# A change to a kernel

A Trainium2 kernel in Tile. Each change is traced through the code before it is run; then its result is given, and at the end why.

## The inputs

From the reference program:

~~~python
D_MODEL = 1024
BATCH = 1
SEQ = 512
DEPTH = 1
ATTN_HEADS = 8
ATTN_HEAD_DIM = 64
ATTN_V_DIM = 2 * ATTN_HEAD_DIM
Q_BLOCK = 128
NUM_BUCKETS = 32
MAX_DISTANCE = 128
SSM_EXPAND = 2
SSM_D_INNER = SSM_EXPAND * D_MODEL
SSM_HEAD_DIM = 64
SSM_HEADS = SSM_D_INNER // SSM_HEAD_DIM
SSM_GROUPS = 4
SSM_HEADS_PER_GROUP = SSM_HEADS // SSM_GROUPS
SSM_STATE = 128
SSM_CONV = 4
SSM_CHUNK = 128
D_FF = 2816
FFN_CONV = 3
RMS_EPS = 1e-6
SUBLN_EPS = 1e-5
Q_COLS = ATTN_HEADS * 2 * ATTN_HEAD_DIM
K_COLS = ATTN_HEADS * 2 * ATTN_HEAD_DIM
V_COLS = ATTN_HEADS * ATTN_V_DIM
Z_COLS = SSM_D_INNER
BC_COLS = SSM_GROUPS * SSM_STATE
XBC_COLS = SSM_D_INNER + 2 * BC_COLS
DT_COLS = SSM_HEADS
GATE_COLS = 2 * D_MODEL
IN_COLS = Q_COLS + K_COLS + V_COLS + Z_COLS + XBC_COLS + DT_COLS + GATE_COLS
kernel_name = "hybrid_diffattn_mamba2_gated_convffn"
~~~

The reference program's inputs, by name, type and shape:

~~~text
x: float32 [1, 512, 1024]
rel_bias: float32 [32, 8]
norm_mix_g: float32 [1, 1024]
w_in: float32 [1, 1024, 10272]
q_norm_g: float32 [1, 64]
k_norm_g: float32 [1, 64]
lambda_q1: float32 [1, 64]
lambda_k1: float32 [1, 64]
lambda_q2: float32 [1, 64]
lambda_k2: float32 [1, 64]
attn_subln_g: float32 [1, 128]
conv_ssm_w: float32 [1, 4, 3072]
conv_ssm_b: float32 [1, 3072]
dt_bias: float32 [1, 32]
a_log: float32 [1, 32]
d_skip: float32 [1, 32]
ssm_norm_g: float32 [1, 2048]
w_proj_attn: float32 [1, 1024, 1024]
w_proj_ssm: float32 [1, 2048, 1024]
w_out: float32 [1, 1024, 1024]
norm_ffn_g: float32 [1, 1024]
w_up: float32 [1, 1024, 5632]
conv_ffn_w: float32 [1, 3, 5632]
conv_ffn_b: float32 [1, 5632]
w_down: float32 [1, 2816, 1024]
~~~

## The kernel

This version passes the check below. Parts that the changes do not touch are left out, as marked.

~~~python
import math
from contextlib import ExitStack
import numpy as np
import concourse.bass as bass
import concourse.tile as tile
from concourse import mybir
from concourse._compat import with_exitstack
F32 = mybir.dt.float32
F32R = mybir.dt.float32r
I32 = mybir.dt.int32
AF = mybir.ActivationFunctionType
ALU = mybir.AluOpType
AX = mybir.AxisListType
PSUM = bass.MemoryType.PSUM
DRAM = bass.MemoryType.DRAM
P = 128
S = 512
D = 1024
NK = 8
NCH = 4
NG = 4
HPG = 8
NH = 8
DFF_T = 22
NEG = -1.0e30
LAM_INIT = 0.8 - 0.6 * math.exp(-0.3 * 0)
C_G1 = 0
C_CW = C_G1 + 8
C_CB = C_CW + 96
C_G2 = C_CB + 24
C_FW = C_G2 + 8
C_FB = C_FW + 132
C_SG = C_FB + 44
C_QG = C_SG + 1
C_KG = C_QG + 1
C_N = C_KG + 1
class Weights:
    def __init__(self, tc, ctx, ws, ahead):
        self.nc, self.tc, self.ws, self.ahead = tc.nc, tc, ws, ahead
        self.raw = ctx.enter_context(tc.tile_pool(name="wraw", bufs=3))
        self.parts = ctx.enter_context(tc.tile_pool(name="wparts", bufs=4))
        self.at = 0
    def next(self):
        nc = self.nc
        with self.tc.high_priority(offset=self.ahead):
            raw = self.raw.tile([P, 1024], F32, name="wr")
            nc.sync.dma_start(out=raw, in_=self.ws[self.at])
            hi = self.parts.tile([P, 1024], F32R, name="wh")
            nc.scalar.copy(out=hi, in_=raw)
            lo = self.parts.tile([P, 1024], F32R, name="wl")
            nc.vector.tensor_sub(out=lo, in0=raw, in1=hi.bitcast(F32))
        self.at += 1
        return hi, lo
@with_exitstack
def block_kernel(ctx, tc, xt, ws, cols, heads, lams, dskip, ssmg, relb, ident_d, ut_d, onehot_d, mline_d, out):
    nc = tc.nc
    V, A, G, T = nc.vector, nc.scalar, nc.gpsimd, nc.tensor
    const = ctx.enter_context(tc.tile_pool(name="const", bufs=1))
    small = ctx.enter_context(tc.tile_pool(name="small", bufs=4))
    dram = ctx.enter_context(tc.tile_pool(name="scratch", bufs=1, space=DRAM))
    mm = ctx.enter_context(tc.tile_pool(name="mm", bufs=3, space=PSUM))
    tpp = ctx.enter_context(tc.tile_pool(name="tpp", bufs=2, space=PSUM))
    sm_ctx = ExitStack()
    sm = sm_ctx.enter_context(tc.tile_pool(name="sm", bufs=3, space=PSUM, reuse_waits="tile"))
    def cst(name, shape, src):
        t = const.tile(shape, F32, name=name)
        nc.sync.dma_start(out=t, in_=src)
        return t
    def rsqrt(v, out_t, n, scale=None):
        it = small.tile([P, 16], I32, name="rsi")[:, :n]
        y = small.tile([P, 16], F32, name="rsy")[:, :n]
        t = small.tile([P, 16], F32, name="rst")[:, :n]
        V.tensor_scalar(out=it, in0=v.bitcast(I32), scalar1=1, scalar2=None, op0=ALU.logical_shift_right)
        V.tensor_scalar(out=y.bitcast(I32), in0=it, scalar1=-1, scalar2=0x5F3759DF, op0=ALU.mult, op1=ALU.add)
        for step in range(3):
            V.scalar_tensor_tensor(out=t, in0=y, scalar=-0.5, in1=y, op0=ALU.mult, op1=ALU.mult)
            V.tensor_mul(out=t, in0=t, in1=v)
            V.scalar_tensor_tensor(out=out_t if step == 2 else y, in0=t, scalar=1.5, in1=y, op0=ALU.add, op1=ALU.mult)
    ident = const.tile([P, P], F32, name="ident")
    ones = const.tile([P, P], F32, name="ones")
    pc = const.tile([P, C_N], F32, name="pc")
    W = Weights(tc, ctx, ws, 600)
    xg_ctx = ExitStack()
    xg_pool = xg_ctx.enter_context(tc.tile_pool(name="xg", bufs=1))
    xH = [xg_pool.tile([P, S], F32R, name=f"xH{k}") for k in range(NK)]
    xL = [xg_pool.tile([P, S], F32R, name=f"xL{k}") for k in range(NK)]
    nc.sync.dma_start(out=pc, in_=cols)
    V.memset(ones, 1.0)
    def row_scale(ssq, col, bc):
        ps = tpp.tile([P, S], F32, name="tp")
        for t in range(4):
            T.matmul(ps[:, t:t + 1], lhsT=ssq[:, t * P:(t + 1) * P], rhs=ones[:, 0:1], start=True, stop=True)
        v = small.tile([P, 4], F32, name="rsv")
        V.tensor_scalar(out=v, in0=ps[:, 0:4], scalar1=1.0 / D, scalar2=1e-6, op0=ALU.mult, op1=ALU.add)
        rsqrt(v, col, 4)
        pb = tpp.tile([P, S], F32, name="tp")
        for t in range(4):
            dg = small.tile([P, P], F32, name="diag")
            V.tensor_scalar(out=dg, in0=ident, scalar1=col[:, t:t + 1], scalar2=None, op0=ALU.mult)
            T.matmul(pb[:, t * P:(t + 1) * P], lhsT=ones, rhs=dg, start=True, stop=True)
        A.copy(out=bc, in_=pb)
    r_col = const.tile([P, 4], F32, name="r_col")
    rh_col = const.tile([P, 4], F32, name="rh_col")
    r_bc = const.tile([P, S], F32, name="r_bc")
    with tc.tile_pool(name="x0", bufs=1, side="right", reuse_waits="tile") as x0:
        ssq = x0.tile([P, S], F32, name="ssq")
        prev = None
        for k in range(NK):
            xk = x0.tile([P, S], F32, name=f"x{k}")
            nc.sync.dma_start(out=xk, in_=xt[:, k])
            if k == 1:
                nc.sync.dma_start(out=ident, in_=ident_d)
            A.activation(out=xH[k], in_=xk, func=AF.Identity, scale=pc[:, C_G1 + k:C_G1 + k + 1], bias=0.0)
            V.scalar_tensor_tensor(out=xL[k], in0=xk, scalar=pc[:, C_G1 + k:C_G1 + k + 1], in1=xH[k].bitcast(F32),
                                   op0=ALU.mult, op1=ALU.subtract)
            sq = x0.tile([P, S], F32, name="sq", bufs=3)
            A.activation(out=sq, in_=xk, func=AF.Square)
            if prev is None:
                prev = sq
            else:
                G.tensor_add(out=ssq, in0=prev, in1=sq)
                prev = ssq
        row_scale(ssq, r_col, r_bc)
    V.tensor_scalar(out=rh_col, in0=r_col, scalar1=0.5, scalar2=None, op0=ALU.mult)
    ut = cst("ut", [P, P], ut_d)
    hd = cst("hd", [32, 2], heads)
    dsk = cst("dsk", [P, 32], dskip.partition_broadcast(P))
    hw = const.tile([P, 120], F32, name="hw")
    V.tensor_scalar(out=hw, in0=pc[:, C_CW:C_CW + 120], scalar1=0.5, scalar2=None, op0=ALU.mult)
    def ctile(get, n, rH, rL):
        ps = mm.tile([P, S], F32, name="mm")
        for k in range(n):
            h, l = get(k)
            T.matmul(ps, lhsT=h, rhs=rH(k), start=(k == 0), stop=False)
            T.matmul(ps, lhsT=h, rhs=rL(k), start=False, stop=False)
            T.matmul(ps, lhsT=l, rhs=rH(k), start=False, stop=(k == n - 1))
        return ps
    def in_ctile():
        h, l = W.next()
        return ctile(lambda k: (h[:, k * P:(k + 1) * P], l[:, k * P:(k + 1) * P]), NK,
                     lambda k: xH[k], lambda k: xL[k])
    def in_block(done):
        u = [W.next() for _ in range(2)]
        for t in range(4):
            ps = mm.tile([P, S], F32, name="mm")[:, :256]
            for k in range(NK):
                h, l = (w[:, (k % 4) * 256:(k % 4 + 1) * 256] for w in u[k // 4])
                sl = slice(t * P, (t + 1) * P)
                T.matmul(ps, lhsT=xH[k][:, sl], rhs=h, start=(k == 0), stop=False)
                T.matmul(ps, lhsT=xH[k][:, sl], rhs=l, start=False, stop=False)
                T.matmul(ps, lhsT=xL[k][:, sl], rhs=h, start=False, stop=(k == NK - 1))
            done(t, ps)
    qcol = const.tile([P, 4, NCH, 32], F32, name="qcol")
    etot = const.tile([P, 32, NCH], F32, name="etot")
    cum_d = dram.tile([NG, NCH, HPG, P], F32, name="cum_d")
    etot_d = dram.tile([32, NCH], F32, name="etot_d")
    ps_dt = in_ctile()
    with tc.tile_pool(name="dtp", bufs=1, side="right", reuse_waits="tile") as dp:
        def rt(name):
            return dp.tile([32, S], F32, name=name)
        nega = dp.tile([32, 1], F32, name="nega")
        tmp, ab, e, u = rt("tmp"), rt("ab"), rt("e"), rt("u")
        dtr, adt, cum, ecum, dtw = rt("dtr"), rt("adt"), rt("cum"), rt("ecum"), rt("dtw")
        one_r = rt("one_r")
        G.memset(one_r, 1.0)
        V.tensor_mul(out=tmp, in0=ps_dt[0:32, :], in1=r_bc[0:32, :])
        A.activation(out=ab, in_=tmp, func=AF.Abs, bias=hd[:, 0:1], scale=1.0)
        A.activation(out=e, in_=ab, func=AF.Exp, scale=-1.0)
        V.tensor_scalar(out=u, in0=e, scalar1=1.0, scalar2=None, op0=ALU.add)
        A.activation(out=ab, in_=u, func=AF.Ln)
        V.scalar_tensor_tensor(out=u, in0=u, scalar=-1.0, in1=e, op0=ALU.add, op1=ALU.subtract)
        V.tensor_sub(out=ab, in0=ab, in1=u)
        V.tensor_scalar(out=tmp, in0=tmp, scalar1=hd[:, 0:1], scalar2=0.0, op0=ALU.add, op1=ALU.max)
        V.tensor_add(out=dtr, in0=tmp, in1=ab)
        A.activation(out=nega, in_=hd[:, 1:2], func=AF.Exp)
        V.tensor_scalar(out=adt, in0=dtr, scalar1=nega[:, 0:1], scalar2=-1.0, op0=ALU.mult, op1=ALU.mult)
        for c in range(NCH):
            sl = slice(c * P, (c + 1) * P)
            V.tensor_tensor_scan(out=cum[:, sl], data0=one_r[:, sl], data1=adt[:, sl], initial=0.0,
                                 op0=ALU.mult, op1=ALU.add)
        for g in range(NG):
            nc.sync.dma_start(out=cum_d[g].rearrange("c h l -> h c l"),
                              in_=cum[g * HPG:(g + 1) * HPG, :].rearrange("h (c l) -> h c l", c=NCH))
        A.activation(out=ecum, in_=cum, func=AF.Exp)
        for c in range(NCH):
            sl = slice(c * P, (c + 1) * P)
            A.activation(out=dtw[:, sl], in_=cum[:, sl], func=AF.Exp, scale=-1.0, bias=cum[:, c * P + P - 1:c * P + P])
        V.tensor_mul(out=dtw, in0=dtw, in1=dtr)
        nc.sync.dma_start(out=etot_d, in_=ecum.rearrange("h (c l) -> h c l", c=NCH)[:, :, P - 1])
        nc.sync.dma_start(out=etot, in_=etot_d.partition_broadcast(P))
        pq = sm.tile([P, S], F32, name="sm")
        for i, src in enumerate((dtr, cum, ecum, dtw)):
            for c in range(NCH):
                o = (i * NCH + c) * 32
                T.transpose(out=pq[:, o:o + 32], in_=src[:, c * P:(c + 1) * P], identity=ident[0:32, 0:32])
        A.copy(out=qcol.rearrange("p a c h -> p (a c h)"), in_=pq)
    c01 = const.tile([P, 2], F32, name="c01")
    gqk = const.tile([P, 1], F32, name="gqk")
    bias_d = dram.tile([P, NH, 256], F32, name="bias_d")
    line_d = dram.tile([NH, 384], F32, name="line_d")
    with tc.tile_pool(name="attb", bufs=1, side="right", reuse_waits="tile") as bp:
        rb = bp.tile([32, NH], F32, name="rb")
        nc.sync.dma_start(out=rb, in_=relb)
        rb31 = bp.tile([32, NH], F32, name="rb31")
        nc.sync.dma_start(out=rb31, in_=relb[31].partition_broadcast(32))
        oh = bp.tile([32, 384], F32, name="oh")
        nc.sync.dma_start(out=oh, in_=onehot_d)
        ml = bp.tile([NH, 384], F32, name="ml")
        nc.sync.dma_start(out=ml, in_=mline_d)
        V.tensor_sub(out=rb, in0=rb, in1=rb31)
        pl = sm.tile([P, S], F32, name="sm")
        T.matmul(pl[0:NH, 0:384], lhsT=rb, rhs=oh, start=True, stop=True)
        V.tensor_add(out=ml, in0=ml, in1=pl[0:NH, 0:384])
        nc.sync.dma_start(out=line_d, in_=ml)
        t0 = bp.tile([P, NH, 256], F32, name="t0")
        nc.sync.dma_start(out=t0, in_=bass.AP(tensor=line_d.tensor, offset=line_d.offset,
                                              ap=[[1, P], [384, NH], [1, 256]]))
        rev = bass.AP(tensor=t0.tensor, offset=t0.offset + 255, ap=[list(t0.ap[0]), [256, NH], [-1, 256]])
        tr = bp.tile([P, NH, 256], F32, name="tr")
        V.tensor_copy(out=tr, in_=rev)
        nc.sync.dma_start(out=bias_d, in_=tr)
        lm = bp.tile([P, 4, 64], F32, name="lm")
        nc.sync.dma_start(out=lm, in_=lams.partition_broadcast(P))
        lp = bp.tile([P, 2, 64], F32, name="lp")
        V.tensor_mul(out=lp, in0=lm[:, 0::2, :], in1=lm[:, 1::2, :])
        ls = bp.tile([P, 2], F32, name="ls")
        V.tensor_reduce(out=ls, in_=lp, axis=AX.X, op=ALU.add)
        A.activation(out=ls, in_=ls, func=AF.Exp)
        V.memset(c01[:, 0:1], 1.0)
        V.scalar_tensor_tensor(out=c01[:, 1:2], in0=ls[:, 1:2], scalar=-LAM_INIT, in1=ls[:, 0:1],
                               op0=ALU.add, op1=ALU.subtract)
        V.scalar_tensor_tensor(out=gqk, in0=pc[:, C_QG:C_QG + 1], scalar=0.125, in1=pc[:, C_KG:C_KG + 1],
                               op0=ALU.mult, op1=ALU.mult)
    mid_ctx = ExitStack()
    accp = mid_ctx.enter_context(tc.tile_pool(name="accp", bufs=1, side="right", reuse_waits="tile"))
    acc = [accp.tile([P, S], F32, name=f"acc{c}") for c in range(8)]
    ssd_ctx = ExitStack()
    sp = ssd_ctx.enter_context(tc.tile_pool(name="ssd", bufs=2, side="right", reuse_waits="tile"))
    def bch(colt, q, c, g):
        return colt[:, q, c, g * HPG:(g + 1) * HPG].unsqueeze(2).to_broadcast([P, HPG, 64])
    def conv_tile(ct, dst):
        ps = in_ctile()
        raw = sp.tile([P, S + 3], F32, name="raw")
        G.memset(raw[:, 0:3], 0.0)
        V.tensor_mul(out=raw[:, 3:], in0=ps, in1=r_bc)
        w = [hw[:, ct * 4 + j:ct * 4 + j + 1] for j in range(4)]
        A.activation(out=dst, in_=raw[:, 3:], func=AF.Identity, scale=w[3], bias=hw[:, 96 + ct:97 + ct])
        for j in (2, 1, 0):
            V.scalar_tensor_tensor(out=dst, in0=raw[:, j:j + S], scalar=w[j], in1=dst, op0=ALU.mult, op1=ALU.add)
        A.activation(out=raw[:, 0:S], in_=dst, func=AF.Tanh)
        V.scalar_tensor_tensor(out=dst, in0=raw[:, 0:S], scalar=1.0, in1=dst, op0=ALU.add, op1=ALU.mult)
    def ssd_in(g):
        st = {}
        todo = []
        def to_tokens(src, dst):
            tp = mm.tile([P, S], F32, name="mm")
            for c in range(NCH):
                T.transpose(out=tp[:, c * P:(c + 1) * P], in_=src[:, c * P:(c + 1) * P], identity=ident)
            for c in range(NCH):
                A.copy(out=dst(c), in_=tp[:, c * P:(c + 1) * P])
        def later(n):
            while len(todo) > n:
                to_tokens(*todo.pop(0))
        st["B"] = sp.tile([P, S], F32, name="Bc")
        conv_tile(16 + g, st["B"])
        st["C"] = sp.tile([P, S], F32, name="Cc")
        conv_tile(20 + g, st["C"])
        st["Bt"] = sp.tile([P, NCH, P], F32, name="Bt")
        todo.append((st["B"], lambda c: st["Bt"][:, c]))
        st["x"] = [sp.tile([P, S], F32, name="xtok", bufs=6) for _ in range(NCH)]
        for j in range(4):
            xc = sp.tile([P, S], F32, name="xc", bufs=3)
            conv_tile(4 * g + j, xc)
            later(1)
            todo.append((xc, lambda c, j=j: st["x"][c][:, j * P:(j + 1) * P]))
        st["z"] = [sp.tile([P, S], F32, name="sz", bufs=5) for _ in range(4)]
        for b in range(2):
            def done(t, ps):
                zs = st["z"][t][:, b * 256:(b + 1) * 256]
                zt = sp.tile([P, 256], F32, name="zt")
                A.activation(out=zs, in_=ps, func=AF.Copy, scale=rh_col[:, t:t + 1])
                A.activation(out=zt, in_=ps, func=AF.Tanh, scale=rh_col[:, t:t + 1])
                V.scalar_tensor_tensor(out=zs, in0=zt, scalar=1.0, in1=zs, op0=ALU.add, op1=ALU.mult)
                if b == 0 and t in (1, 3):
                    later(1 if t == 1 else 0)
            in_block(done)
        st["gb"] = sp.tile([P, S], F32, name="gb")
        nc.sync.dma_start(out=st["gb"], in_=ssmg[g].partition_broadcast(P))
        return st
    def ssd_core(g, st):
        yH = sp.tile([P, 4, S], F32R, name="yH", bufs=1)
        yL = sp.tile([P, 4, S], F32R, name="yL", bufs=1)
        h3 = lambda t: t.rearrange("p (h d) -> p h d", h=HPG)
        def pre(c):
            cs = slice(c * P, (c + 1) * P)
            xk = st["x"][c]
            dec = sp.tile([P, HPG, P], F32, name="dec", bufs=3)
            nc.sync.dma_start(out=dec, in_=cum_d[g, c].partition_broadcast(P))
            for h in range(HPG):
                V.tensor_scalar(out=dec[:, h], in0=dec[:, h], scalar1=qcol[:, 1, c, g * HPG + h:g * HPG + h + 1],
                                scalar2=0.0, op0=ALU.subtract, op1=ALU.min)
            A.activation(out=dec, in_=dec, func=AF.Exp)
            pcb = sm.tile([P, S], F32, name="sm")[:, :P]
            T.matmul(pcb, lhsT=st["B"][:, cs], rhs=st["C"][:, cs], start=True, stop=True)
            cb = sp.tile([P, P], F32, name="cb")
            V.tensor_mul(out=cb, in0=pcb, in1=ut)
            V.tensor_mul(out=dec, in0=dec, in1=cb.unsqueeze(1).to_broadcast([P, HPG, P]))
            xdt = sp.tile([P, S], F32, name="xdt")
            V.tensor_mul(out=h3(xdt), in0=h3(xk), in1=bch(qcol, 0, c, g))
            xw = None
            if c < NCH - 1:
                xw = sp.tile([P, S], F32, name="xw")
                G.tensor_mul(out=h3(xw), in0=h3(xk), in1=bch(qcol, 3, c, g))
            t1 = sp.tile([P, S], F32, name="t1")
            G.tensor_mul(out=h3(t1), in0=h3(xk),
                         in1=dsk[:, g * HPG:(g + 1) * HPG].unsqueeze(2).to_broadcast([P, HPG, 64]))
            return dec, xdt, xw, t1
        state = None
        nxt = pre(0)
        for c in range(NCH):
            cs = slice(c * P, (c + 1) * P)
            dec, xdt, xw, t1 = nxt
            if c > 0:
                yo = sm.tile([P, S], F32, name="sm")
                T.matmul(yo, lhsT=st["C"][:, cs], rhs=state, start=True, stop=True)
                t2 = sp.tile([P, S], F32, name="t2", bufs=1)
                V.tensor_mul(out=h3(t2), in0=h3(yo), in1=bch(qcol, 2, c, g))
                G.tensor_add(out=t1, in0=t1, in1=t2)
            if c < NCH - 1:
                pst = sm.tile([P, S], F32, name="sm")
                T.matmul(pst, lhsT=st["Bt"][:, c], rhs=xw, start=True, stop=True)
                ns = sp.tile([P, S], F32, name="state")
                if c == 0:
                    A.copy(out=ns, in_=pst)
                else:
                    G.tensor_mul(out=h3(ns), in0=h3(state),
                                 in1=etot[:, g * HPG:(g + 1) * HPG, c:c + 1].to_broadcast([P, HPG, 64]))
                    V.tensor_add(out=ns, in0=ns, in1=pst)
                state = ns
                nxt = pre(c + 1)
            yd = sm.tile([P, S], F32, name="sm")
            for h in range(HPG):
                T.matmul(yd[:, h * 64:(h + 1) * 64], lhsT=dec[:, h], rhs=xdt[:, h * 64:(h + 1) * 64],
                         start=True, stop=True)
            y = sp.tile([P, S], F32, name="y")
            V.tensor_add(out=y, in0=t1, in1=yd)
            V.tensor_mul(out=y, in0=y, in1=st["z"][c])
            ss = small.tile([P, 1], F32, name="ss")
            A.activation(out=t1, in_=y, func=AF.Square, accum_out=ss)
            v = small.tile([P, 1], F32, name="ssv")
            V.tensor_scalar(out=v, in0=ss, scalar1=1.0 / S, scalar2=1e-5, op0=ALU.mult, op1=ALU.add)
            rs = small.tile([P, 1], F32, name="ssr")
            rsqrt(v, rs, 1)
            V.scalar_tensor_tensor(out=y, in0=y, scalar=rs[:, 0:1], in1=st["gb"], op0=ALU.mult, op1=ALU.mult)
            tp = tpp.tile([P, S], F32, name="tp")
            for j in range(4):
                T.transpose(out=tp[:, j * P:(j + 1) * P], in_=y[:, j * P:(j + 1) * P], identity=ident)
            tp3 = tp.rearrange("p (j l) -> p j l", j=4)
            A.copy(out=yH[:, :, cs], in_=tp3)
            V.tensor_sub(out=yL[:, :, cs], in0=tp3, in1=yH[:, :, cs].bitcast(F32))
        return yH, yL
    def ssd_proj(g, yH, yL):
        for q in range(4):
            h, l = W.next()
            for i in range(2):
                c = 2 * q + i
                ps = ctile(lambda k: (h[:, (i * 4 + k) * P:(i * 4 + k + 1) * P], l[:, (i * 4 + k) * P:(i * 4 + k + 1) * P]),
                           4, lambda k: yH[:, k, :], lambda k: yL[:, k, :])
                if g == 0:
                    A.copy(out=acc[c], in_=ps)
                else:
                    V.tensor_add(out=acc[c], in0=acc[c], in1=ps)
    st = ssd_in(0)
    prev = None
    for g in range(NG):
        ys = ssd_core(g, st)
        if prev is not None:
            ssd_proj(g - 1, *prev)
        prev = ys
        if g + 1 < NG:
            st = ssd_in(g + 1)
    ssd_proj(NG - 1, *prev)
    ssd_ctx.close()
    ya_pool = mid_ctx.enter_context(tc.tile_pool(name="ya", bufs=1, side="right", reuse_waits="tile"))
    yaH = [ya_pool.tile([P, S], F32R, name=f"yaH{h}") for h in range(NH)]
    yaL = [ya_pool.tile([P, S], F32R, name=f"yaL{h}") for h in range(NH)]
    gp = mid_ctx.enter_context(tc.tile_pool(name="gt", bufs=1, side="right", reuse_waits="tile"))
    att_ctx = ExitStack()
    ap = att_ctx.enter_context(tc.tile_pool(name="att", bufs=2, side="right", reuse_waits="tile"))
    bias = ap.tile([P, NH, 256], F32, name="bias", bufs=1)
    nc.sync.dma_start(out=bias, in_=bias_d)
    def att_in():
        st = {}
        for nm in ("q", "k"):
            raw = ap.tile([P, 4, 4, 64], F32, name="qk", bufs=4)
            ss = ap.tile([P, 16], F32, name="qkss")
            def done(t, ps):
                A.copy(out=raw[:, t].rearrange("p a d -> p (a d)"), in_=ps)
                sq = ap.tile([P, 4, 64], F32, name="qksq")
                A.activation(out=sq.rearrange("p a d -> p (a d)"), in_=ps, func=AF.Square, scale=r_col[:, t:t + 1])
                V.tensor_reduce(out=ss[:, t * 4:(t + 1) * 4], in_=sq, axis=AX.X, op=ALU.add)
            in_block(done)
            v = small.tile([P, 16], F32, name="qkv")
            V.tensor_scalar(out=v, in0=ss, scalar1=1.0 / 64, scalar2=1e-6, op0=ALU.mult, op1=ALU.add)
            rr = small.tile([P, 16], F32, name="qkr")
            rsqrt(v, rr, 16)
            V.tensor_mul(out=rr.rearrange("p (t a) -> p t a", t=4), in0=rr.rearrange("p (t a) -> p t a", t=4),
                         in1=r_col.unsqueeze(2).to_broadcast([P, 4, 4]))
            V.tensor_mul(out=raw.rearrange("p t a d -> p (t a) d"), in0=raw.rearrange("p t a d -> p (t a) d"),
                         in1=rr.unsqueeze(2).to_broadcast([P, 16, 64]))
            st[nm] = raw
        vt = ap.tile([P, 4, 256], F32, name="vt")
        def done(t, ps):
            A.activation(out=vt[:, t], in_=ps, func=AF.Copy, scale=r_col[:, t:t + 1])
        in_block(done)
        st["v"] = vt
        return st
    pending = []
    def drain(n):
        while len(pending) > n:
            pending.pop(0)()
    def att_head(h, st):
# ... lines 423 to 425 left out
        for nm in ("q", "k"):
            tp = tpp.tile([P, S], F32, name="tp")
            for t in range(4):
                T.transpose(out=tp[:, t * P:(t + 1) * P],
                            in_=st[nm][:, t, 2 * hh:2 * hh + 2, :].rearrange("p a d -> p (a d)"), identity=ident)
            qk[nm] = ap.tile([P, S], F32, name=nm + "T")
            if nm == "q":
                A.copy(out=qk[nm], in_=tp)
            else:
                A.activation(out=qk[nm], in_=tp, func=AF.Copy, scale=gqk[:, 0:1])
        qT, kT = qk["q"], qk["k"]
        hold = {}
        def values(i, a):
            n = (i + 1) * P
            if i == 0:
                hold["po"] = pop.tile([P, S], F32, name="po")
            po = hold["po"]
            tp = tpp.tile([P, S], F32, name="tp")
            for b in range(i + 1):
                T.transpose(out=tp[:, b * P:(b + 1) * P], in_=a[:, b * P:(b + 1) * P], identity=ident)
            aT = ap.tile([P, S], F32, name="aT")
            A.copy(out=aT[:, :n], in_=tp[:, :n])
            for b in range(i + 1):
                T.matmul(po[:, i * P:(i + 1) * P], lhsT=aT[:, b * P:(b + 1) * P], rhs=vt[:, b, hh * P:(hh + 1) * P],
                         start=(b == 0), stop=(b == i))
            if i == 3:
                norm(po)
        def norm(po):
            o = ap.tile([P, 4, P], F32, name="o")
            sq = ap.tile([P, 4, P], F32, name="osq", bufs=1)
            A.activation(out=sq.rearrange("p a d -> p (a d)"), in_=po, func=AF.Square)
            v = small.tile([P, 4], F32, name="ov")
            V.tensor_reduce(out=v, in_=sq, axis=AX.X, op=ALU.add)
            V.tensor_scalar(out=v, in0=v, scalar1=1.0 / P, scalar2=1e-5, op0=ALU.mult, op1=ALU.add)
            rr = small.tile([P, 4], F32, name="orr")
            rsqrt(v, rr, 4)
            V.tensor_scalar(out=rr, in0=rr, scalar1=1.0 - LAM_INIT, scalar2=None, op0=ALU.mult)
            V.tensor_mul(out=o, in0=po.rearrange("p (a d) -> p a d", a=4), in1=rr.unsqueeze(2).to_broadcast([P, 4, P]))
            pending.append(lambda: finish(o))
        def finish(o):
            tp = tpp.tile([P, S], F32, name="tp")
            for t in range(4):
                T.transpose(out=tp[:, t * P:(t + 1) * P], in_=o[:, t], identity=ident)
            sg = pc[:, C_SG:C_SG + 1]
            A.activation(out=yaH[h], in_=tp, func=AF.Copy, scale=sg)
            V.scalar_tensor_tensor(out=yaL[h], in0=tp, scalar=sg, in1=yaH[h].bitcast(F32),
                                   op0=ALU.mult, op1=ALU.subtract)
        for i in range(4):
            n = (i + 1) * P
            nb = min(n, 256)
            pr, nm, ss = [], small.tile([P, 2], F32, name="nm"), small.tile([P, 2], F32, name="es")
            for m in range(2):
                lg = lgp.tile([P, S], F32, name="lg")
                T.matmul(lg[:, :n], lhsT=qT[m * 64:(m + 1) * 64, i * P:(i + 1) * P], rhs=kT[m * 64:(m + 1) * 64, :n],
                         start=True, stop=True)
                V.tensor_add(out=lg[:, n - nb:n], in0=lg[:, n - nb:n], in1=bias[:, h, 256 - nb:256])
                V.tensor_reduce(out=nm[:, m:m + 1], in_=lg[:, :n], axis=AX.X, op=ALU.max, negate=True)
                p_ = ap.tile([P, S], F32, name="p", bufs=5)
                A.activation(out=p_[:, :n], in_=lg[:, :n], func=AF.Exp, bias=nm[:, m:m + 1], accum_out=ss[:, m:m + 1])
                pr.append(p_)
            V.reciprocal(out=ss, in_=ss)
            V.tensor_mul(out=ss, in0=ss, in1=c01)
            V.tensor_scalar(out=pr[1][:, :n], in0=pr[1][:, :n], scalar1=ss[:, 1:2], scalar2=None, op0=ALU.mult)
            V.scalar_tensor_tensor(out=pr[0][:, :n], in0=pr[0][:, :n], scalar=ss[:, 0:1], in1=pr[1][:, :n],
                                   op0=ALU.mult, op1=ALU.add)
            drain(1)
            pending.append(lambda i=i, a=pr[0]: values(i, a))
    sm_ctx.close()
    ps_ctx = ExitStack()
    lgp = ps_ctx.enter_context(tc.tile_pool(name="lgp", bufs=2, space=PSUM, reuse_waits="tile"))
    pop = ps_ctx.enter_context(tc.tile_pool(name="pop", bufs=1, space=PSUM, reuse_waits="tile"))
    st = att_in()
# ... lines 498 to 501 left out
        st = nst
# ... lines 503 to 506 left out
    mp = mix_ctx.enter_context(tc.tile_pool(name="mixp", bufs=1, reuse_waits="tile"))
    mH = [mp.tile([P, S], F32R, name=f"mH{c}") for c in range(8)]
    mL = [mp.tile([P, S], F32R, name=f"mL{c}") for c in range(8)]
    if True:
        for c in range(8):
            ps = in_ctile()
            gt = gp.tile([P, S], F32, name="gt", bufs=2)
# ... lines 514 to 516 left out
        for c in range(8):
            ps = in_ctile()
            gt = gp.tile([P, S], F32, name="gt", bufs=2)
# ... lines 520 to 524 left out
            m = gp.tile([P, S], F32, name="m")
            V.scalar_tensor_tensor(out=m, in0=gt, scalar=1.0, in1=pa, op0=ALU.add, op1=ALU.mult)
            V.tensor_add(out=m, in0=m, in1=acc[c])
            A.activation(out=mH[c], in_=m, func=AF.Copy, scale=0.5)
            V.scalar_tensor_tensor(out=mL[c], in0=m, scalar=0.5, in1=mH[c].bitcast(F32),
                                   op0=ALU.mult, op1=ALU.subtract)
    mid_ctx.close()
    x1p = ctx.enter_context(tc.tile_pool(name="x1p", bufs=1, side="right", reuse_waits="tile"))
    x1 = [x1p.tile([P, S], F32, name=f"x1{c}") for c in range(8)]
    hH = [x1p.tile([P, S], F32R, name=f"hH{c}") for c in range(8)]
    hL = [x1p.tile([P, S], F32R, name=f"hL{c}") for c in range(8)]
    r2_col = const.tile([P, 4], F32, name="r2_col")
    r2_bc = const.tile([P, S], F32, name="r2_bc")
    with tc.tile_pool(name="wo", bufs=2, side="right", reuse_waits="tile") as op:
        ssq = op.tile([P, S], F32, name="ssq2", bufs=1)
        prev = None
        for c in range(8):
            h, l = W.next()
            ps = ctile(lambda k: (h[:, k * P:(k + 1) * P], l[:, k * P:(k + 1) * P]), NK,
                       lambda k: mH[k], lambda k: mL[k])
            xk = op.tile([P, S], F32, name="xr")
            nc.sync.dma_start(out=xk, in_=xt[:, c])
            V.tensor_add(out=x1[c], in0=xk, in1=ps)
            g2 = pc[:, C_G2 + c:C_G2 + c + 1]
            A.activation(out=hH[c], in_=x1[c], func=AF.Copy, scale=g2)
            V.scalar_tensor_tensor(out=hL[c], in0=x1[c], scalar=g2, in1=hH[c].bitcast(F32),
                                   op0=ALU.mult, op1=ALU.subtract)
            sq = op.tile([P, S], F32, name="sq2", bufs=3)
            A.activation(out=sq, in_=x1[c], func=AF.Square)
            if prev is None:
                prev = sq
            else:
                G.tensor_add(out=ssq, in0=prev, in1=sq)
                prev = ssq
        row_scale(ssq, r2_col, r2_bc)
    mix_ctx.close()
    xg_ctx.close()
    fp = ctx.enter_context(tc.tile_pool(name="ffa", bufs=1, reuse_waits="tile"))
    aH = [fp.tile([P, S], F32R, name=f"aH{i}") for i in range(DFF_T)]
    aL = [fp.tile([P, S], F32R, name=f"aL{i}") for i in range(DFF_T)]
    ft = ctx.enter_context(tc.tile_pool(name="fft", bufs=2, side="right", reuse_waits="tile"))
    def up_tile(ct, dst):
        h, l = W.next()
        ps = ctile(lambda k: (h[:, k * P:(k + 1) * P], l[:, k * P:(k + 1) * P]), NK, lambda k: hH[k], lambda k: hL[k])
        raw = ft.tile([P, S + 2], F32, name="uraw")
        G.memset(raw[:, 0:2], 0.0)
        V.tensor_mul(out=raw[:, 2:], in0=ps, in1=r2_bc)
        w = [pc[:, C_FW + ct * 3 + j:C_FW + ct * 3 + j + 1] for j in range(3)]
        A.activation(out=dst, in_=raw[:, 2:], func=AF.Identity, scale=w[2], bias=pc[:, C_FB + ct:C_FB + ct + 1])
        for j in (1, 0):
            V.scalar_tensor_tensor(out=dst, in0=raw[:, j:j + S], scalar=w[j], in1=dst, op0=ALU.mult, op1=ALU.add)
    for i in range(DFF_T):
        ug = ft.tile([P, S], F32, name="ug")
        up_tile(i, ug)
        A.activation(out=ug, in_=ug, func=AF.Silu)
        uv = ft.tile([P, S], F32, name="uv")
        up_tile(DFF_T + i, uv)
        V.tensor_mul(out=uv, in0=uv, in1=ug)
        A.copy(out=aH[i], in_=uv)
        V.tensor_sub(out=aL[i], in0=uv, in1=aH[i].bitcast(F32))
    units = {}
    for c in range(8):
        def get(k):
            b = c * DFF_T + k
            if b // 8 not in units:
                units[b // 8] = W.next()
            return tuple(w[:, (b % 8) * P:(b % 8 + 1) * P] for w in units[b // 8])
        ps = ctile(get, DFF_T, lambda k: aH[k], lambda k: aL[k])
        V.tensor_add(out=x1[c], in0=x1[c], in1=ps)
        nc.sync.dma_start(out=out[c], in_=x1[c])
def _buckets():
    n = np.arange(-127, 257)
    nf = np.maximum(n, 1).astype(np.float32)
    large = 16 + (np.log(nf / np.float32(16)) / np.float32(math.log(8.0)) * np.float32(16)).astype(np.int32)
    b = np.where(n < 16, np.maximum(n, 0), np.minimum(large, 31))
    onehot = ((np.arange(32)[:, None] == b[None, :]) & (n >= 0)[None, :]).astype(np.float32)
    mline = np.broadcast_to(np.where(n < 0, NEG, 0.0).astype(np.float32), (NH, 384))
    return onehot, np.ascontiguousarray(mline)
def kernel(x, rel_bias, norm_mix_g, w_in, q_norm_g, k_norm_g, lambda_q1, lambda_k1, lambda_q2, lambda_k2,
# ... lines 604 to 607 left out
    def ctiles(w):
        k, c = w.shape
        return w.reshape(k // P, P, c // P, P).transpose(2, 1, 0, 3)
    def chan(w):
        return ctiles(w).reshape(-1, P, 1024)
    def tok(w):
        return w.reshape(2, 4, P, -1, 256).transpose(3, 0, 2, 1, 4).reshape(-1, P, 1024)
# ... lines 615 to 626 left out
    pa, wo, up = chan(w_proj_attn), chan(w_out), chan(w_up)
    pssm = w_proj_ssm.reshape(4, 4, P, 4, 2, P).transpose(0, 3, 2, 4, 1, 5).reshape(4, 4, P, 1024)
    dn = ctiles(w_down).transpose(0, 2, 1, 3).reshape(22, 8, P, P).transpose(0, 2, 1, 3).reshape(22, P, 1024)
    def ssd_in(g):
        return [xbc[16 + g:17 + g], xbc[20 + g:21 + g], xbc[4 * g:4 * g + 4], z_[4 * g:4 * g + 4]]
# ... lines 632 to 648 left out
    def colsof(v):
        return v.reshape(-1, P).T
    cols = np.concatenate([
# ... lines 652 to 655 left out
        colsof(attn_subln_g), colsof(np.tile(q_norm_g, 2)), colsof(np.tile(k_norm_g, 2))], axis=1)
# ... lines 657 to 673 left out
    args = [nc.dram_tensor(n, a.shape, mybir.dt.from_np(a.dtype), kind="ExternalInput").ap() for n, a in arrays.items()]
    args.append(nc.dram_tensor("out_y", (8, P, S), F32, kind="ExternalOutput").ap())
# ... lines 676 to 681 left out
~~~

## The check

Each version is built for the chip and then run in the instruction-level simulator with its race detector on. The run must end, and the outputs must be finite and agree with the reference within bounds. A version can fail by a data race, a semaphore race, a deadlock, NaN or inf, wrong values, a read of memory that it has not written, or a refusal by the build. The simulator fills memory that was never written with NaN and refuses most reads of bytes that still belong to an earlier tile. Tile gives a tile its slot at its first write; tiles of one tag take their slots in the order in which the code first writes them, while other ready work may be reordered; a deadlock over slots is found when the kernel is built. The race detector takes semaphore waits and drains, with what follows from them, as order. Queue order serves between TensorE's matmuls and transposes, except in the row-tile case below; on another engine it does not order a compute instruction's write after an earlier compute instruction's read, whatever the distance. It also counts as data races, when nothing orders them, two engines on one PSUM bank and 32-partition quadrant, reads included; two matmuls from different row tiles of one tiling mode into one bank and quadrant; and two Pool instructions in which different Q7 cores both read or both write the same 16 partitions, the cores being counted from each operand's start partition. A wait on an engine's compute instruction covers its earlier compute instructions. Most reads of SBUF or PSUM bytes last written under another tensor's name are refused, padding included.

## Change 1, to the kernel above

~~~diff
--- before.py
+++ after.py
@@ -86,41 +86,44 @@
     xL = [xg_pool.tile([P, S], F32R, name=f"xL{k}") for k in range(NK)]
     nc.sync.dma_start(out=pc, in_=cols)
     V.memset(ones, 1.0)
-    def row_scale(ssq, col, bc):
-        ps = tpp.tile([P, S], F32, name="tp")
+    def row_scale(sqs, n, col, bc, pool, alt):
+        ps = [(alt if t < 2 else tpp).tile([P, S], F32, name="sm" if t < 2 else "tp") for t in range(4)]
+        for k, sq in enumerate(sqs):
+            for t in range(4):
+                T.matmul(ps[t][:, 0:1], lhsT=sq[:, t * P:(t + 1) * P], rhs=ones[:, 0:1], start=(k == 0), stop=(k == n - 1))
+        v = small.tile([P, 4], F32, name="rsv")
         for t in range(4):
-            T.matmul(ps[:, t:t + 1], lhsT=ssq[:, t * P:(t + 1) * P], rhs=ones[:, 0:1], start=True, stop=True)
-        v = small.tile([P, 4], F32, name="rsv")
-        V.tensor_scalar(out=v, in0=ps[:, 0:4], scalar1=1.0 / D, scalar2=1e-6, op0=ALU.mult, op1=ALU.add)
+            V.tensor_scalar(out=v[:, t:t + 1], in0=ps[t][:, 0:1], scalar1=1.0 / D, scalar2=1e-6, op0=ALU.mult, op1=ALU.add)
         rsqrt(v, col, 4)
         pb = tpp.tile([P, S], F32, name="tp")
+        dg = pool.tile([P, 4, P], F32, name="diag")
         for t in range(4):
-            dg = small.tile([P, P], F32, name="diag")
-            V.tensor_scalar(out=dg, in0=ident, scalar1=col[:, t:t + 1], scalar2=None, op0=ALU.mult)
-            T.matmul(pb[:, t * P:(t + 1) * P], lhsT=ones, rhs=dg, start=True, stop=True)
+            V.tensor_scalar(out=dg[:, t], in0=ident, scalar1=col[:, t:t + 1], scalar2=None, op0=ALU.mult)
+            T.matmul(pb[:, t * P:(t + 1) * P], lhsT=ones, rhs=dg[:, t], start=True, stop=True)
         A.copy(out=bc, in_=pb)
     r_col = const.tile([P, 4], F32, name="r_col")
     rh_col = const.tile([P, 4], F32, name="rh_col")
     r_bc = const.tile([P, S], F32, name="r_bc")
+    mid_ctx = ExitStack()
     with tc.tile_pool(name="x0", bufs=1, side="right", reuse_waits="tile") as x0:
-        ssq = x0.tile([P, S], F32, name="ssq")
-        prev = None
-        for k in range(NK):
-            xk = x0.tile([P, S], F32, name=f"x{k}")
-            nc.sync.dma_start(out=xk, in_=xt[:, k])
-            if k == 1:
-                nc.sync.dma_start(out=ident, in_=ident_d)
-            A.activation(out=xH[k], in_=xk, func=AF.Identity, scale=pc[:, C_G1 + k:C_G1 + k + 1], bias=0.0)
-            V.scalar_tensor_tensor(out=xL[k], in0=xk, scalar=pc[:, C_G1 + k:C_G1 + k + 1], in1=xH[k].bitcast(F32),
-                                   op0=ALU.mult, op1=ALU.subtract)
-            sq = x0.tile([P, S], F32, name="sq", bufs=3)
-            A.activation(out=sq, in_=xk, func=AF.Square)
-            if prev is None:
-                prev = sq
-            else:
-                G.tensor_add(out=ssq, in0=prev, in1=sq)
-                prev = ssq
-        row_scale(ssq, r_col, r_bc)
+        with tc.high_priority(offset=100000):
+            xa = [x0.tile([P, 2, S], F32, name=f"x{k}") for k in range(NK // 2)]
+            for k in range(NK // 2):
+                nc.sync.dma_start(out=xa[k], in_=xt[:, 2 * k:2 * k + 2])
+            nc.sync.dma_start(out=ident, in_=ident_d)
+        def squares():
+            for k in range(NK):
+                xk = xa[k // 2][:, k % 2]
+                g1 = pc[:, C_G1 + k:C_G1 + k + 1]
+                A.activation(out=xH[k], in_=xk, func=AF.Identity, scale=g1, bias=0.0)
+                V.scalar_tensor_tensor(out=xL[k], in0=xk, scalar=g1, in1=xH[k].bitcast(F32), op0=ALU.mult, op1=ALU.subtract)
+                sq = x0.tile([P, S], F32, name="sq", bufs=4)
+                if k % 2 == 0:
+                    G.tensor_mul(out=sq, in0=xk, in1=xk)
+                else:
+                    A.activation(out=sq, in_=xk, func=AF.Square)
+                yield sq
+        row_scale(squares(), NK, r_col, r_bc, x0, sm)
     V.tensor_scalar(out=rh_col, in0=r_col, scalar1=0.5, scalar2=None, op0=ALU.mult)
     ut = cst("ut", [P, P], ut_d)
     hd = cst("hd", [32, 2], heads)
@@ -151,32 +154,32 @@
                 T.matmul(ps, lhsT=xL[k][:, sl], rhs=h, start=False, stop=(k == NK - 1))
             done(t, ps)
     qcol = const.tile([P, 4, NCH, 32], F32, name="qcol")
+    ncum = const.tile([P, NCH, 32], F32, name="ncum")
     etot = const.tile([P, 32, NCH], F32, name="etot")
     cum_d = dram.tile([NG, NCH, HPG, P], F32, name="cum_d")
     etot_d = dram.tile([32, NCH], F32, name="etot_d")
+    line_d = dram.tile([NH, 384], F32, name="line_d")
     ps_dt = in_ctile()
     with tc.tile_pool(name="dtp", bufs=1, side="right", reuse_waits="tile") as dp:
         def rt(name):
             return dp.tile([32, S], F32, name=name)
         nega = dp.tile([32, 1], F32, name="nega")
-        tmp, ab, e, u = rt("tmp"), rt("ab"), rt("e"), rt("u")
-        dtr, adt, cum, ecum, dtw = rt("dtr"), rt("adt"), rt("cum"), rt("ecum"), rt("dtw")
-        one_r = rt("one_r")
-        G.memset(one_r, 1.0)
+        tmp, ab, e, u, dtr, cum, ecum = (rt(n) for n in ("tmp", "ab", "e", "u", "dtr", "cum", "ecum"))
         V.tensor_mul(out=tmp, in0=ps_dt[0:32, :], in1=r_bc[0:32, :])
         A.activation(out=ab, in_=tmp, func=AF.Abs, bias=hd[:, 0:1], scale=1.0)
         A.activation(out=e, in_=ab, func=AF.Exp, scale=-1.0)
         V.tensor_scalar(out=u, in0=e, scalar1=1.0, scalar2=None, op0=ALU.add)
         A.activation(out=ab, in_=u, func=AF.Ln)
         V.scalar_tensor_tensor(out=u, in0=u, scalar=-1.0, in1=e, op0=ALU.add, op1=ALU.subtract)
-        V.tensor_sub(out=ab, in0=ab, in1=u)
         V.tensor_scalar(out=tmp, in0=tmp, scalar1=hd[:, 0:1], scalar2=0.0, op0=ALU.add, op1=ALU.max)
+        V.tensor_sub(out=tmp, in0=tmp, in1=u)
         V.tensor_add(out=dtr, in0=tmp, in1=ab)
         A.activation(out=nega, in_=hd[:, 1:2], func=AF.Exp)
+        adt, dtw = e, ab
         V.tensor_scalar(out=adt, in0=dtr, scalar1=nega[:, 0:1], scalar2=-1.0, op0=ALU.mult, op1=ALU.mult)
         for c in range(NCH):
             sl = slice(c * P, (c + 1) * P)
-            V.tensor_tensor_scan(out=cum[:, sl], data0=one_r[:, sl], data1=adt[:, sl], initial=0.0,
+            V.tensor_tensor_scan(out=cum[:, sl], data0=ones[0:32, :], data1=adt[:, sl], initial=0.0,
                                  op0=ALU.mult, op1=ALU.add)
         for g in range(NG):
             nc.sync.dma_start(out=cum_d[g].rearrange("c h l -> h c l"),
@@ -194,36 +197,29 @@
                 o = (i * NCH + c) * 32
                 T.transpose(out=pq[:, o:o + 32], in_=src[:, c * P:(c + 1) * P], identity=ident[0:32, 0:32])
         A.copy(out=qcol.rearrange("p a c h -> p (a c h)"), in_=pq)
+        V.tensor_scalar(out=ncum, in0=qcol[:, 1], scalar1=-1.0, scalar2=None, op0=ALU.mult)
+    accp = mid_ctx.enter_context(tc.tile_pool(name="accp", bufs=1, side="right", reuse_waits="tile"))
+    acc = [accp.tile([P, S], F32, name=f"acc{c}") for c in range(8)]
     c01 = const.tile([P, 2], F32, name="c01")
     gqk = const.tile([P, 1], F32, name="gqk")
-    bias_d = dram.tile([P, NH, 256], F32, name="bias_d")
-    line_d = dram.tile([NH, 384], F32, name="line_d")
-    with tc.tile_pool(name="attb", bufs=1, side="right", reuse_waits="tile") as bp:
-        rb = bp.tile([32, NH], F32, name="rb")
-        nc.sync.dma_start(out=rb, in_=relb)
-        rb31 = bp.tile([32, NH], F32, name="rb31")
-        nc.sync.dma_start(out=rb31, in_=relb[31].partition_broadcast(32))
-        oh = bp.tile([32, 384], F32, name="oh")
+    def att_consts(bp):
+        rb = bp.tile([32, 2 * NH], F32, name="xc", bufs=3)
+        nc.sync.dma_start(out=rb[:, :NH], in_=relb)
+        nc.sync.dma_start(out=rb[:, NH:], in_=relb[31].partition_broadcast(32))
+        oh = bp.tile([32, 384], F32, name="xdt")
         nc.sync.dma_start(out=oh, in_=onehot_d)
-        ml = bp.tile([NH, 384], F32, name="ml")
+        ml = bp.tile([NH, 384], F32, name="xw")
         nc.sync.dma_start(out=ml, in_=mline_d)
-        V.tensor_sub(out=rb, in0=rb, in1=rb31)
+        V.tensor_sub(out=rb[:, :NH], in0=rb[:, :NH], in1=rb[:, NH:])
         pl = sm.tile([P, S], F32, name="sm")
-        T.matmul(pl[0:NH, 0:384], lhsT=rb, rhs=oh, start=True, stop=True)
+        T.matmul(pl[0:NH, 0:384], lhsT=rb[:, :NH], rhs=oh, start=True, stop=True)
         V.tensor_add(out=ml, in0=ml, in1=pl[0:NH, 0:384])
         nc.sync.dma_start(out=line_d, in_=ml)
-        t0 = bp.tile([P, NH, 256], F32, name="t0")
-        nc.sync.dma_start(out=t0, in_=bass.AP(tensor=line_d.tensor, offset=line_d.offset,
-                                              ap=[[1, P], [384, NH], [1, 256]]))
-        rev = bass.AP(tensor=t0.tensor, offset=t0.offset + 255, ap=[list(t0.ap[0]), [256, NH], [-1, 256]])
-        tr = bp.tile([P, NH, 256], F32, name="tr")
-        V.tensor_copy(out=tr, in_=rev)
-        nc.sync.dma_start(out=bias_d, in_=tr)
-        lm = bp.tile([P, 4, 64], F32, name="lm")
+        lm = bp.tile([P, 4, 64], F32, name="t1")
         nc.sync.dma_start(out=lm, in_=lams.partition_broadcast(P))
-        lp = bp.tile([P, 2, 64], F32, name="lp")
+        lp = bp.tile([P, 2, 64], F32, name="y")
         V.tensor_mul(out=lp, in0=lm[:, 0::2, :], in1=lm[:, 1::2, :])
-        ls = bp.tile([P, 2], F32, name="ls")
+        ls = small.tile([P, 2], F32, name="ls")
         V.tensor_reduce(out=ls, in_=lp, axis=AX.X, op=ALU.add)
         A.activation(out=ls, in_=ls, func=AF.Exp)
         V.memset(c01[:, 0:1], 1.0)
@@ -231,9 +227,6 @@
                                op0=ALU.add, op1=ALU.subtract)
         V.scalar_tensor_tensor(out=gqk, in0=pc[:, C_QG:C_QG + 1], scalar=0.125, in1=pc[:, C_KG:C_KG + 1],
                                op0=ALU.mult, op1=ALU.mult)
-    mid_ctx = ExitStack()
-    accp = mid_ctx.enter_context(tc.tile_pool(name="accp", bufs=1, side="right", reuse_waits="tile"))
-    acc = [accp.tile([P, S], F32, name=f"acc{c}") for c in range(8)]
     ssd_ctx = ExitStack()
     sp = ssd_ctx.enter_context(tc.tile_pool(name="ssd", bufs=2, side="right", reuse_waits="tile"))
     def bch(colt, q, c, g):
@@ -297,14 +290,13 @@
             dec = sp.tile([P, HPG, P], F32, name="dec", bufs=3)
             nc.sync.dma_start(out=dec, in_=cum_d[g, c].partition_broadcast(P))
             for h in range(HPG):
-                V.tensor_scalar(out=dec[:, h], in0=dec[:, h], scalar1=qcol[:, 1, c, g * HPG + h:g * HPG + h + 1],
-                                scalar2=0.0, op0=ALU.subtract, op1=ALU.min)
-            A.activation(out=dec, in_=dec, func=AF.Exp)
+                A.activation(out=dec[:, h], in_=dec[:, h], func=AF.Exp, bias=ncum[:, c, g * HPG + h:g * HPG + h + 1])
             pcb = sm.tile([P, S], F32, name="sm")[:, :P]
             T.matmul(pcb, lhsT=st["B"][:, cs], rhs=st["C"][:, cs], start=True, stop=True)
             cb = sp.tile([P, P], F32, name="cb")
             V.tensor_mul(out=cb, in0=pcb, in1=ut)
-            V.tensor_mul(out=dec, in0=dec, in1=cb.unsqueeze(1).to_broadcast([P, HPG, P]))
+            V.scalar_tensor_tensor(out=dec, in0=dec, scalar=1.0, in1=cb.unsqueeze(1).to_broadcast([P, HPG, P]),
+                                   op0=ALU.min, op1=ALU.mult)
             xdt = sp.tile([P, S], F32, name="xdt")
             V.tensor_mul(out=h3(xdt), in0=h3(xk), in1=bch(qcol, 0, c, g))
             xw = None
@@ -344,7 +336,7 @@
                          start=True, stop=True)
             y = sp.tile([P, S], F32, name="y")
             V.tensor_add(out=y, in0=t1, in1=yd)
-            V.tensor_mul(out=y, in0=y, in1=st["z"][c])
+            G.tensor_mul(out=y, in0=y, in1=st["z"][c])
             ss = small.tile([P, 1], F32, name="ss")
             A.activation(out=t1, in_=y, func=AF.Square, accum_out=ss)
             v = small.tile([P, 1], F32, name="ssv")
@@ -379,6 +371,7 @@
         prev = ys
         if g + 1 < NG:
             st = ssd_in(g + 1)
+    att_consts(sp)
     ssd_proj(NG - 1, *prev)
     ssd_ctx.close()
     ya_pool = mid_ctx.enter_context(tc.tile_pool(name="ya", bufs=1, side="right", reuse_waits="tile"))
@@ -387,8 +380,6 @@
     gp = mid_ctx.enter_context(tc.tile_pool(name="gt", bufs=1, side="right", reuse_waits="tile"))
     att_ctx = ExitStack()
     ap = att_ctx.enter_context(tc.tile_pool(name="att", bufs=2, side="right", reuse_waits="tile"))
-    bias = ap.tile([P, NH, 256], F32, name="bias", bufs=1)
-    nc.sync.dma_start(out=bias, in_=bias_d)
     def att_in():
         st = {}
         for nm in ("q", "k"):
@@ -435,6 +426,10 @@
                 A.activation(out=qk[nm], in_=tp, func=AF.Copy, scale=gqk[:, 0:1])
         qT, kT = qk["q"], qk["k"]
         hold = {}
+        b0 = ap.tile([P, 256], F32, name="b0")
+        nc.sync.dma_start(out=b0, in_=bass.AP(tensor=line_d.tensor, offset=line_d.offset + 384 * h, ap=[[1, P], [1, 256]]))
+        bias = ap.tile([P, 256], F32, name="bias")
+        G.tensor_copy(out=bias, in_=bass.AP(tensor=b0.tensor, offset=b0.offset + 255, ap=[list(b0.ap[0]), [-1, 256]]))
         def values(i, a):
             n = (i + 1) * P
             if i == 0:
@@ -478,7 +473,7 @@
                 lg = lgp.tile([P, S], F32, name="lg")
                 T.matmul(lg[:, :n], lhsT=qT[m * 64:(m + 1) * 64, i * P:(i + 1) * P], rhs=kT[m * 64:(m + 1) * 64, :n],
                          start=True, stop=True)
-                V.tensor_add(out=lg[:, n - nb:n], in0=lg[:, n - nb:n], in1=bias[:, h, 256 - nb:256])
+                V.tensor_add(out=lg[:, n - nb:n], in0=lg[:, n - nb:n], in1=bias[:, 256 - nb:256])
                 V.tensor_reduce(out=nm[:, m:m + 1], in_=lg[:, :n], axis=AX.X, op=ALU.max, negate=True)
                 p_ = ap.tile([P, S], F32, name="p", bufs=5)
                 A.activation(out=p_[:, :n], in_=lg[:, :n], func=AF.Exp, bias=nm[:, m:m + 1], accum_out=ss[:, m:m + 1])
@@ -535,28 +530,23 @@
     hL = [x1p.tile([P, S], F32R, name=f"hL{c}") for c in range(8)]
     r2_col = const.tile([P, 4], F32, name="r2_col")
     r2_bc = const.tile([P, S], F32, name="r2_bc")
-    with tc.tile_pool(name="wo", bufs=2, side="right", reuse_waits="tile") as op:
-        ssq = op.tile([P, S], F32, name="ssq2", bufs=1)
-        prev = None
-        for c in range(8):
-            h, l = W.next()
-            ps = ctile(lambda k: (h[:, k * P:(k + 1) * P], l[:, k * P:(k + 1) * P]), NK,
-                       lambda k: mH[k], lambda k: mL[k])
-            xk = op.tile([P, S], F32, name="xr")
-            nc.sync.dma_start(out=xk, in_=xt[:, c])
-            V.tensor_add(out=x1[c], in0=xk, in1=ps)
-            g2 = pc[:, C_G2 + c:C_G2 + c + 1]
-            A.activation(out=hH[c], in_=x1[c], func=AF.Copy, scale=g2)
-            V.scalar_tensor_tensor(out=hL[c], in0=x1[c], scalar=g2, in1=hH[c].bitcast(F32),
-                                   op0=ALU.mult, op1=ALU.subtract)
-            sq = op.tile([P, S], F32, name="sq2", bufs=3)
-            A.activation(out=sq, in_=x1[c], func=AF.Square)
-            if prev is None:
-                prev = sq
-            else:
-                G.tensor_add(out=ssq, in0=prev, in1=sq)
-                prev = ssq
-        row_scale(ssq, r2_col, r2_bc)
+    with tc.tile_pool(name="rsp", bufs=2, space=PSUM, reuse_waits="tile") as rsp, tc.tile_pool(name="wo", bufs=2, side="right", reuse_waits="tile") as op:
+        def squares():
+            for c in range(8):
+                h, l = W.next()
+                ps = ctile(lambda k: (h[:, k * P:(k + 1) * P], l[:, k * P:(k + 1) * P]), NK,
+                           lambda k: mH[k], lambda k: mL[k])
+                xk = op.tile([P, S], F32, name="xr")
+                nc.sync.dma_start(out=xk, in_=xt[:, c])
+                V.tensor_add(out=x1[c], in0=xk, in1=ps)
+                g2 = pc[:, C_G2 + c:C_G2 + c + 1]
+                A.activation(out=hH[c], in_=x1[c], func=AF.Copy, scale=g2)
+                V.scalar_tensor_tensor(out=hL[c], in0=x1[c], scalar=g2, in1=hH[c].bitcast(F32),
+                                       op0=ALU.mult, op1=ALU.subtract)
+                sq = op.tile([P, S], F32, name="sq2", bufs=3)
+                A.activation(out=sq, in_=x1[c], func=AF.Square)
+                yield sq
+        row_scale(squares(), 8, r2_col, r2_bc, op, rsp)
     mix_ctx.close()
     xg_ctx.close()
     fp = ctx.enter_context(tc.tile_pool(name="ffa", bufs=1, reuse_waits="tile"))
~~~

### Trace

1. The hunks, in order.
 - `row_scale` takes a generator `sqs` and accumulates column sums in four PSUM tiles, two tagged "sm" from `alt` and two tagged "tp". `dg` becomes one [P,4,P] tile in a passed pool.
 - The x0 block loads four [P,2,S] tiles at high priority, and `sq` has 4 buffers. The even squares are on Pool.
 - The dt block adds `ncum`, makes `adt` alias `e` and `dtw` alias `ab`, and lets the scan read `ones[0:32, :]`. `line_d` is declared earlier.
 - The attb pool becomes `att_consts(sp)`, borrowing tags xc, xdt, xw, t1 and y. `bias_d` goes, and `accp` opens earlier.
 - `pre` does Exp per head with bias `ncum`, then min 1 and multiply. The `y` times z product moves to Pool.
 - Each head loads `b0` and reverses it into `bias`.
 - The wo block opens `rsp` (PSUM, 2 buffers) and yields squares.

2. `row_scale`, first call. Tiles t=0,1 take two of the three sm banks, and t=2,3 take both tp banks. At k=0 every t has `start=True`, which clears that bank's bits. At k=1..6 both flags are false, and at k=7 `stop` is true. Could one group's start clear another's bits? Each group has a bank of its own, so the Trainium skill's account of the zero region, a whole 2 KiB bank by the quadrants written, touches no neighbour. Only column 0 is read, and it is written.

3. `pb` is a third "tp" tile against two buffers. It is first written after `v` depends on all four reads. The slot of ps[2] frees when its `V.tensor_scalar` is done, and that read needs only matmuls already written. There is no cycle. `pb` gets columns 0..511 in four matmuls, each with start, and nothing accumulates across them; the copy reads all 512.

4. The generator. `for k, sq in enumerate(sqs)` emits the square k and then its four matmuls. `sq` has 4 buffers; the fifth (k=4) waits for the matmuls of k=0, which come earlier in the code. In wo `sq2` has 3, and the fourth waits on the matmuls of c=0. The `ctile` matmuls use mm and never tp, so holding both tp banks through that loop starves nothing printed there.

5. x0 loads. `xt[:, k]` gave [P,S], so `xt[:, 2 * k:2 * k + 2]` is [P,2,S], matching `xa[k]`. k=0 reads xa[0][:,0], k=5 reads xa[2][:,1], k=7 reads xa[3][:,1]. `ident` is loaded before `dg` reads it. The high-priority DMAs write fresh tiles and wait on nothing. `G.tensor_mul` on Pool has SBUF operands starting at partition 0, which is legal, and each core stays in its own 16 partitions.

6. dt block. Before: ab = ln(u) - corr, dtr = tmp + ab. After: tmp = max(..) - corr, dtr = tmp + ab. The sum is the same up to rounding. Does `adt` overwrite a live `e`? The last read of e is the `u` correction, before it in the code, and Tile tracks the write after read. `ab` is last read by the dtr add, then overwritten through `dtw` by the four Exp calls. The transposes read dtr, cum, ecum and dtw, none of them aliased to another. In the scan, `ones[0:32, :]` is [32,128] and `adt[:, sl]` is [32,128]; shapes agree, and the memset of ones wrote the bytes.

7. `ncum` is [P,4,32] = minus qcol[:,1], written whole before any `pre`. The index `[:, c, g*8+h]` reaches 3,31 at most. dec[s,h,l] = exp(cum_l - cum_s). For l >= s this is at most 1 apart from rounding. For l < s it was clamped before the exponential and is now clamped after it. Can it overflow? The exponent is the decay summed over up to 127 steps; past about 88 the result is inf. Then min(inf, 1.0) = 1 and the product with cb, where `ut` masks it, is zero, as before. No inf times zero is formed. The printed inputs do not bound dt times A, so an inf in `dec` on the way stays possible; it cannot reach an output.

8. The new `scalar_tensor_tensor` has dec [P,8,128] in SBUF and a broadcast cb, the shapes of the former multiply. All start at partition 0. `G.tensor_mul(out=y, in0=y, in1=st["z"][c])` has SBUF operands only; yd in PSUM is still read by V.

9. `att_consts`. It sits after ssd_core(3) and before ssd_proj(3). rb (tag xc, 3 buffers) gets columns 0:8 and 8:16 by DMA, and the subtraction reads both. oh [32,384] and ml [8,384] are written over the extent read. lm is 4*64 = 256 columns, fully loaded. Earlier holders of xc, xdt, xw, t1 and y are all consumed in ssd_core(3) or before, so slots free without depending on the borrowers. `pl` takes an sm bank before `sm_ctx.close()`. `ls` has its own tag in small.

10. Bias. Formerly tr[p,h,j] = line[h, p+255-j]. Now b0[p,j] = line_d[384h + p + j], with p+j at most 382 < 384, and the copy reads b0 at 255-j: same value. The read begins at offset 255 and ends at 0, inside the tile that the DMA filled. h=7 begins at 2688 and ends at 3070 of 3072. The DMA follows the write of `line_d` by Tile's tracking. Slices 128:256 for i=0 and 0:256 after it are right. The first lines of att_head are left out; the printed ones use `h`, its parameter.

11. SBUF space at the ssd peak. Approximate bytes per partition: sp about 101 KiB, acc 16, weights 44, xg 32, const about 10.5, small about 2.4. That is near 206 of 208, so the difference counts. The diag tag leaves small: 4*512 = 2048 bytes less. Added are ncum 512 and ls at most 128 (4 slots of 32). Borrowed tags do not grow, since 1536 bytes is below 2048. The net is 1408 bytes less than the passing kernel. The att pool loses 8 KiB and gains 4. The wo pool gains 2 KiB, with a total near 183 KiB.

12. PSUM. At x0: mm 3 + tpp 2 + sm 3 = 8. In wo: mm 3 + tpp 2 + rsp 2 = 7 if `ps_ctx` is closed by then; its close lies in the left-out lines 503 to 506, apparently with the creation of `mix_ctx`. No printed line contradicts it.

13. Pool stack. `accp` opens on the right after dtp has closed and before sp; ya, gt and att follow as before. The early `mid_ctx = ExitStack()` holds nothing during x0 and dtp, so right-side order is kept.

14. Weighing. No ordering, slot or space fault was found. The riskiest new access is the unclamped Exp, closed by `scalar=1.0 ... op0=ALU.min` before the masked multiply, with a residue if an intermediate inf itself is objected to. Next is the `rsp` bank count, resting on a line not shown. The forecast is a pass.

Verdict before the run: it passes the check (chance of passing: 77 in 100).

### Result

The version produced NaN or inf.

~~~text
NonfiniteError: dt.float32@dec_896_set+256:[[1024, 128], [1, 128]]_acted has 3841 nonfinite elements, 23.443603515625%
~~~

## Trying a fix

Step 7 found this overflow. In the message, row step 1024 is HPG*P, `+256` is head h=2, and 3841 of 16384 elements are 23.44 percent, fewer than the 8128 with l < s. The check refuses the Exp output itself, so the exponent must be clamped before Exp.

~~~diff
--- before.py
+++ after.py
@@ -290,4 +290,7 @@
             dec = sp.tile([P, HPG, P], F32, name="dec", bufs=3)
             nc.sync.dma_start(out=dec, in_=cum_d[g, c].partition_broadcast(P))
+            V.scalar_tensor_tensor(out=dec, in0=dec, scalar=1.0,
+                                   in1=qcol[:, 1, c, g * HPG:(g + 1) * HPG].unsqueeze(2).to_broadcast([P, HPG, P]),
+                                   op0=ALU.mult, op1=ALU.min)
             for h in range(HPG):
                 A.activation(out=dec[:, h], in_=dec[:, h], func=AF.Exp, bias=ncum[:, c, g * HPG + h:g * HPG + h + 1])
~~~

After the minimum, `dec` holds at most cum_s, and `ncum` is exactly its negative, so every exponent is at most 0 and Exp gives at most 1. Entries with l >= s keep their value apart from rounding, and `ut` masks the rest. No tile is added, so space and slots stay as they were. The remaining risk is a second fault hidden by this early stop, in `att_consts`, the per-head bias or the `rsp` banks. Chance of passing: 85 in 100.

The patched version passed the check.

The run confirms that holding the exponent at or below 0 before Exp removes the overflow; the patched version was not run on a chip. The patch cures the fault and keeps the per-head Exp with bias `ncum`. It gives VectorE back the one pass over `dec` in each `pre` that the change took from it, now in one instruction where there were eight, and the later `op0=ALU.min` with 1.0 has no overflow left to clamp. Of the Exp calls in the dt block, all but the one that makes `nega` have exponents at or below 0, and the change left that one as it was.

## Why change 1 failed

The deciding rule is the check's own: it lists "NaN or inf" as a failure without limiting it to the outputs, and the message shows it applied to an intermediate tile.

Before the change, `op0=ALU.subtract, op1=ALU.min` with `scalar2=0.0` kept the exponent at or below 0 ahead of Exp.

On a chip (not run) the code would bring inf to 1 by the minimum and then to 0 through `ut`, so likely only the checker objects.

The trace in hindsight. Step 7 found the place and the arithmetic, then let the inf pass because "it cannot reach an output", which is true of the values but does not meet the check. The check names "NaN or inf" as a failure apart from its demand that the outputs be finite, so the fate after the minimum was the wrong test. Step 14 reduced the matter to a residue "if an intermediate inf itself is objected to", although the stated failure class already covers it.

The magnitude was left at "do not bound dt times A". Over 127 steps an average decay of only about 0.7 per step suffices for an exponent of 88.7, with `nega` an exponential and `dtr` a softplus.

The sums rechecked in steps 10 to 12 (382, 3070, 1408 bytes, 8 banks) hold. The doubt that step 14 kept about the `rsp` banks, for want of a printed line, is settled by the run: the patched version passes with that code left alone.

To carry over. When a clamp moves from before an exponential to after it, work out the largest exponent on the elements that a later mask discards. Where the check rejects inf on the way, a later minimum or mask does not excuse it.
